# A change to a kernel

A Trainium2 kernel in Tile. Each change is traced through the code before it is run; then its result is given, and at the end why.

## The inputs

From the reference program:

~~~python
D_MODEL = 1024
BATCH = 1
SEQ = 512
DEPTH = 2
HEAD_DIM = 64
N_Q_HEADS = 8
N_KV_HEADS = 2
GQA_GROUP = N_Q_HEADS // N_KV_HEADS
ATTN_WIDTH = N_Q_HEADS * HEAD_DIM
KV_WIDTH = N_KV_HEADS * HEAD_DIM
N_CONV_GROUPS = 8
CONV_WIDTH = N_CONV_GROUPS * HEAD_DIM
MIX_WIDTH = ATTN_WIDTH + CONV_WIDTH
CONV_K = 3
WINDOW = 128
BLOCK = 128
D_FF = 2816
NORM_EPS = 1e-6
Q_END = ATTN_WIDTH
K_END = Q_END + KV_WIDTH
V_END = K_END + KV_WIDTH
CB_END = V_END + CONV_WIDTH
CC_END = CB_END + CONV_WIDTH
CH_END = CC_END + CONV_WIDTH
IN_WIDTH = CH_END
kernel_name = "hybrid_macaron_swa_shortconv"
_drawn_inputs = setup_inputs
def setup_inputs(seed: int = 0) -> dict:
    key = jax.random.key(seed)
    ks = jax.random.split(key, 20)
    f32 = jnp.float32
    def w(k, shape, fan_in):
        return jax.random.normal(k, shape, f32) * (fan_in ** -0.5)
    def gain(k, shape):
        return 1.0 + 0.05 * jax.random.normal(k, shape, f32)
    return {
        "x": jax.random.normal(ks[0], (BATCH, SEQ, D_MODEL), f32),
        "ffn1_norm": gain(ks[1], (DEPTH, D_MODEL)),
        "ffn1_wg": w(ks[2], (DEPTH, D_MODEL, D_FF), D_MODEL),
        "ffn1_wu": w(ks[3], (DEPTH, D_MODEL, D_FF), D_MODEL),
        "ffn1_wd": w(ks[4], (DEPTH, D_FF, D_MODEL), D_FF),
        "mix_norm": gain(ks[5], (DEPTH, D_MODEL)),
        "w_in": w(ks[6], (DEPTH, D_MODEL, IN_WIDTH), D_MODEL),
        "conv_w": w(ks[7], (DEPTH, CONV_K, CONV_WIDTH), CONV_K),
        "attn_sink": 0.5 * jax.random.normal(ks[8], (DEPTH, N_Q_HEADS), f32),
        "w_out": w(ks[9], (DEPTH, MIX_WIDTH, D_MODEL), MIX_WIDTH),
        "ffn2_norm": gain(ks[10], (DEPTH, D_MODEL)),
        "ffn2_wg": w(ks[11], (DEPTH, D_MODEL, D_FF), D_MODEL),
        "ffn2_wu": w(ks[12], (DEPTH, D_MODEL, D_FF), D_MODEL),
        "ffn2_wd": w(ks[13], (DEPTH, D_FF, D_MODEL), D_FF),
        "final_norm": gain(ks[14], (D_MODEL,)),
    }
def setup_inputs(seed=0):
    import zlib
    import numpy as np
    out = dict(_drawn_inputs(seed))
    spreads = {}
    factors = {'attn_sink': 5.274}
    for name, (base, spread) in spreads.items():
        noise = np.random.default_rng([zlib.crc32(name.encode()), seed]).standard_normal(out[name].shape)
        drawn = base * np.exp(spread * noise) if base else spread * noise
        out[name] = __import__('jax').numpy.asarray(drawn.astype(out[name].dtype))
    for name, factor in factors.items():
        out[name] = (out[name] * factor).astype(out[name].dtype)
    return out
~~~

## The kernel

This version passes the check below. Parts that the changes do not touch are left out, as marked.

~~~python
from contextlib import ExitStack, nullcontext
import concourse.bass as bass
import concourse.tile as tile
from concourse import mybir
from concourse.masks import make_identity
from concourse._compat import with_exitstack
F32 = mybir.dt.float32
F32R = mybir.dt.float32r
BF16 = mybir.dt.bfloat16
I32 = mybir.dt.int32
U16 = mybir.dt.uint16
AF = mybir.ActivationFunctionType
ALU = mybir.AluOpType
P = 128
D = 1024
S = 512
DEPTH = 2
HD = 64
NH = 8
NKV = 2
FF = 2816
KC = D // P
NT = S // P
EPS = 1e-6
FAR = -3.0e38
H = S // 2
INNER = (
    ("p", 0), ("w", 1), ("d", (0,)), ("w", 3), ("w", 5), ("w", 7), ("w", 9), ("s", (3, 5, None)),
    ("d", (1,)), ("s", (7, 9, 2)),
)
FIRST = INNER[:1] + INNER[1:]
LAST = INNER[:-3] + (("s", (1, 3, None)), ("s", (5, 7, None)), ("d", (9, 10)))
FORMS = ("a11", "a12", "s2", "s3", "s1", "a22", "s4")
EARLY = ("a11", "a12", "s3", "s2", "a22", "s1", "s4")
SCORES_AT = (3, 4, 5, 6, 10, 8, 9, 12)
TURN_AT = (5, None, None, None, 12, None, None, 14)
SEND_AT = (None, 5, 6, 7, None, 9, 10, None)
JOIN_AT = (None, 8, 9, 10, None, 12, 13, None)
VALUES_AT = (7, 10, 11, 13, 14, 14, 15, 16)
WARM = 3
XT_TAGS = ("sc", "aux", "aux", "mm", "sc", "sc", "aux", "aux")
OPEN = 3
SPLIT_AHEAD = 3
LOAD_AHEAD = 4
CHAINS = (
    ("x", "b11", True), ("w", "b21", True), ("x", "t2", False), ("y", "t3", True),
    ("x", "t1", False), ("y", "t4", False), ("x", "b22", False),
)
SHARES = (
# ... lines 50 to 52 left out
CHAINS_EARLY = (
    ("x", "b11", True), ("w", "b21", True), ("y", "t3", True), ("x", "t2", False),
    ("y", "t4", False), ("x", "t1", False), ("z", "b22", True),
)
SHARES_EARLY = (
# ... lines 58 to 60 left out
PAIRS = ((0, 1), (2, 3), (4, 5), (6, 7), (8, 9))
PAIRS_FIRST = ((0, 1), (4, 5), (2, 3), (6, 7), (8, 9))
THREES = ((0, 1, 2), (3, 4, 10), (5, 6, 8), (7, 9, 13), (11, 12, 14))
THREES_EARLY = ((0, 1, 2), (3, 4, 11), (5, 6, 8), (7, 9, 10), (12, 13, 14))
EXTRA = (("b21+",), ("t1", "t2+"), ("b22", "t4", "t3+"), ("t1+", "t4+"), ("b22+",), (), ())
EXTRA_EARLY = (
    ("t3", "t3+"), ("t2",), ("t4", "t1", "t2+"), ("b22", "t4+", "t1+"), ("b22+",), (), (),
)
ENDS_EARLY = ((1, (0, 0)), (4, (1, 0)), (5, (1, 1)), (6, (0, 1)))
# ... lines 70 to 89 left out
):
    nc = tc.nc
    pe, act, dve = (mybir.EngineType.PE, mybir.EngineType.Activation, mybir.EngineType.DVE)
    const = ctx.enter_context(tc.tile_pool(name="const", bufs=1))
    xpool = ctx.enter_context(tc.tile_pool(name="xpool", bufs=1))
    wpool = ctx.enter_context(tc.tile_pool(name="wpool", bufs=1))
    work = ctx.enter_context(tc.tile_pool(name="work", bufs=1))
    ps = ctx.enter_context(tc.tile_pool(name="ps", bufs=1, space=bass.MemoryType.PSUM))
    def psum(tag, shape, name):
        return ps.tile(shape, F32, tag=tag, bufs={"mm": 4, "sc": 2, "aux": 2}[tag], name=name)
    def g2(name, dt=F32, shape=(P, S)):
        return work.tile(list(shape), dt, tag="g2", bufs=11, name=name)
    def g8(name, dt=F32R, shape=(P, 2, 2, S)):
        return work.tile(list(shape), dt, tag="g8", bufs=4, name=name)
    def behind(*those):
        stack = ExitStack()
        for one in those:
            if one is not None:
                stack.enter_context(tc.issue_after(one.ins))
        return stack
    def parts_of(name):
        t = g8(name)
        return t[:, 0], t[:, 1]
    def stock(name, dt=F32, shape=(P, KC, P)):
        return wpool.tile(list(shape), dt, tag="raw", bufs=8, name=name)
    def both(name, dt=F32R, shape=(P, 2, KC // 2, H)):
        t = xpool.tile(list(shape), dt, tag="xf", bufs=8, name=name)
        return t[:, 0], t[:, 1]
    def small(name, n=NT, dt=F32):
        return work.tile([P, n], dt, tag="small", bufs=16, name=name)
    def f32(ap):
        return ap.bitcast(F32)
    zero = const.tile([P, S], BF16, name="zero")
    nc.vector.memset(zero, 0.0)
    idle = psum("sc", [P, S], "idle")
    def spin(n, into=idle):
        for _ in range(n):
            nc.tensor.matmul(into, zero[:, :P], zero, start=True, stop=True)
    spin(WARM)
    NROW = KC + 24
    rows = [work.tile([n, P], F32, tag=f"rows{n}", bufs=1, name=f"rows{n}") for n in (KC, NROW - KC)]
    sink = const.tile([P, DEPTH * NH], F32, name="sink")
    def load_rest():
        nc.sync.dma_start(rows[1], conv_w.rearrange("l k (c p) -> (l k c) p", p=P))
        nc.sync.dma_start(sink, attn_sink.rearrange("l h -> (l h)").partition_broadcast(P))
    ident = const.tile([P, P], F32, name="ident")
    make_identity(nc, ident)
    ones = const.tile([P, P], F32, name="ones")
    nc.gpsimd.memset(ones, 1.0)
    ones_r = const.tile([P, P], F32R, name="ones_r")
    nc.gpsimd.tensor_copy(ones_r, ones)
    par = const.tile([P, NROW], F32, name="par")
    def turn_rows(i):
        n = rows[i].shape[0]
        rp = psum("aux", [P, n], f"par_ps{i}")
        nc.tensor.transpose(rp, rows[i], ident[:n, :n])
        nc.scalar.copy(par[:, KC * i : KC * i + n], rp)
    def conv_of(l, k, c):
        at = KC + 12 * l + 4 * k + c
        return par[:, at : at + 1]
    units = []
    order = []
    raw_of, split_of = {}, {}
    beside, spare = set(), set()
    state = {"raw": 0, "split": 0, "group": 0, "late": None}
    def add_unit(*unit):
        units.append(unit)
        return len(units) - 1
    def rows_of(src, k0, kc, col, wide):
        return src[k0 * P : (k0 + kc) * P, col : col + wide].rearrange("(k p) n -> p k n", p=P)
    def load(r, n, a, b):
        if n in beside:
            for i, (src, k0, kc, col, wide) in enumerate(units[n]):
                state["load"] = nc.sync.dma_start(
                    r[:, :, i * wide : (i + 1) * wide], rows_of(src, k0, kc, col, wide)
                )
            return
        src, k0, _, col, wide = units[n][0]
        state["load"] = nc.sync.dma_start(r[:, a:b, :], rows_of(src, k0 + a, b - a, col, wide))
    def need_raw(u):
        while state["raw"] <= min(u, len(units) - 1):
            n = state["raw"]
            _, _, kc, _, wide = units[n][0]
            if n in spare:
                if n - 1 not in spare:
                    state["spare"] = both(f"raw_{n}", F32, (P, 2, kc, wide))
                r = state["spare"][n - 1 in spare]
            else:
                room = g2 if kc == 1 else stock
                r = room(f"raw_{n}", shape=(P, kc, wide * (2 if n in beside else 1)))
            if n >= OPEN:
                with behind(state["load"] if kc == 1 or n in spare else None):
                    load(r, n, 0, kc)
            for more in () if n in beside else units[n][1:]:
                nc.gpsimd.dma_start(out=r, in_=rows_of(*more), accum_op=ALU.add)
            raw_of[n] = r
            state["raw"] += 1
    def split(hi, lo, raw, eng=nc.vector):
        cast = nc.scalar.copy(hi, raw)
        state["sub"] = eng.tensor_sub(lo, raw, f32(hi))
        return cast
    def split_far(hi, lo, raw):
        nc.scalar.activation(lo, raw, AF.Copy, scale=-1.0)
        state["cast"] = nc.scalar.copy(hi, raw)
        return nc.gpsimd.dma_start(out=f32(lo), in_=raw, accum_op=ALU.add)
    def need_split(g):
        while state["split"] <= min(g, len(order) - 1):
            n = state["split"]
            u, what = order[n]
            far = what == "far"
            if what in (None, "wide", "far"):
                need_raw(u if far else u + LOAD_AHEAD)
                raw = raw_of.pop(u)
            else:
                what, h, how, at = what
                last = {"a11": 0, "a12": 2, "s2": 1, "s3": 3, "s1": 1, "a22": 4, "s4": 2}[what]
                if at in (PAIRS, PAIRS_FIRST):
                    need_raw(u + max(at[last][h], at[2][h]) + LOAD_AHEAD)
                else:
                    need_raw(u + at[last][h] + 2 * LOAD_AHEAD - 1)
                a11, s1, a12, s3, a22 = (raw_of.get(u + at[i][h]) for i in range(5))
                if what == "s2":
                    late = state["late"] if h else None
                    late = state["sub"].ins if h == 2 else late
                    late = state["weight"].ins if at is THREES_EARLY or how == "next" else late
                    late = state["gate"].ins if how == "first" else late
                    with tc.issue_after(late) if late else nullcontext():
# ... lines 217 to 219 left out
            hi = wpool.tile(shape, F32R, tag="wh", bufs=4, name=f"wh_{n}")
            lo = wpool.tile(shape, F32R, tag="wl", bufs=4, name=f"wl_{n}")
# ... lines 222 to 247 left out
    def take_split(ahead=SPLIT_AHEAD):
        n = state["group"]
        ahead = min(ahead, 2) if n < 8 else ahead
        state["group"] += 1
        need_split(n + ahead)
        return n, *split_of.pop(n)
    def group(rhs, between=None, own=None, order=range(KC), tag="mm"):
        n, hi, lo = own or take_split()
        acc = psum(tag, [P, S], f"acc_{n}")
        order = order[: len(rhs)]
        first, last = order[0], order[-1]
# ... lines 259 to 272 left out
    def by_hand():
        state["region"] = tc.manual_schedule(engines={pe})
        state["region"].__enter__()
    def by_itself():
        state["region"].__exit__(None, None, None)
# ... lines 278 to 313 left out
    def down(acts, blocks, open_):
        last = len(blocks) - 1
        def products(acc, t, i, wh, wl):
            tok = slice(t * P, (t + 1) * P)
            ah, al = acts[blocks[i]]
            for k in range(2):
                for n, (a, w) in enumerate(((ah, wh), (al, wh), (ah, wl))):
                    nc.tensor.matmul(
# ... lines 322 to 324 left out
                        start=i + k + n == 0 and fresh[t],
                        stop=i == last and k == 1 and n == 2,
                        skip_group_check=not fresh[t],
                    )
        for o in range(2):
# ... lines 330 to 333 left out
            ]
            for i in range(last + 1):
                _, wh, wl = take_split()
                for t in range(NT):
                    products(accs[t], t, i, wh, wl)
                    if i == last:
                        yield t, o, accs[t]
    def plan():
        def plain(wg, wu, b):
            for w in (wg, wu):
                for j in range(2):
                    order.append((add_unit((w, 0, KC, (2 * b + j) * P, P)), None))
        def seven(at, how, wide=2):
            u = len(units)
            parts = (((0, 0),), ((1, 0), (1, 1)), ((0, 1),), ((1, 0), (0, 0)), ((1, 1),))
            place = PAIRS if wide == 2 else THREES_EARLY if how == "early" else THREES
            place = PAIRS_FIRST if how == "first" else place
            for n in range(5 * wide):
                i, h = next((i, row.index(n)) for i, row in enumerate(place) if n in row)
                add_unit(*(at(o, j, h) for o, j in parts[i]))
            forms = EARLY if how == "early" else FORMS
            order.extend((u, (what, h, how, place)) for what in forms for h in range(wide))
        def ffn(wg, wu, wd, stages):
            for what, b in stages:
                if what == "p" and stages is FIRST:
                    plain(wg, wu, b)
                elif what == "p":
                    for k in range(0, KC, 2):
                        u = add_unit(*((w, k, 2, 2 * b * P, 2 * P) for w in (wg, wu)))
                        beside.add(u)
                        order.append((u, None))
                if what == "w":
                    seven(
                        lambda o, j, h: ((wg, wu)[o], KC // 2 * j + 2 * h, 2, 2 * b * P, S),
                        {1: "first", 3: "next"}.get(b) if stages is FIRST else None,
                    )
                if what == "s":
                    def at(o, j, h):
                        k = 2 * b[2] + j if h == 2 else 2 * b[j] + 2 * h
                        return wd, k, 1 if h == 2 else 2, o * S, S
                    seven(
                        at,
                        "early" if (what, b) == stages[-1] else "share",
                        2 if b[2] is None else 3,
                    )
                if what != "d":
                    continue
                end = (what, b) == stages[-1]
                for half in range(2):
                    for k in b:
                        u = add_unit((wd, 2 * k, 2, half * S, S))
                        if b == (1,):
                            spare.add(u)
                        if half == 0 or not end or stages is not LAST:
                            order.append((u, "wide"))
        for l in range(DEPTH):
            ffn(ffn1_wg[l], ffn1_wu[l], ffn1_wd[l], INNER if l else FIRST)
            for c in MIX_COLS:
                for j in range(2):
                    order.append((add_unit((w_in[l], 0, KC, (2 * c + j) * P, P)), None))
            seven(
                lambda o, j, h: (w_out[l], KC // 2 * j + 2 * h, 2, o * S, S), "early"
            )
            spare.update((len(units) - 2, len(units) - 1))
            ffn(ffn2_wg[l], ffn2_wu[l], ffn2_wd[l], INNER if l + 1 < DEPTH else LAST)
    MIX_COLS = (2, 0, 1, 5, 7, 3, 6, 8, 4)
    plan()
    stream_of = [xpool.tile([P, 2, S], F32, tag=f"x{n}", name=f"x{n}") for n in range(4)]
    def xt(t, o):
        return stream_of[2 * o + t // 2][:, t % 2, :]
    def junk(name):
        return work.tile([P, S], BF16, tag="junk", bufs=1, name=name)
    eps = const.tile([P, 1], F32, name="eps")
    nc.gpsimd.memset(eps, EPS)
    def newton(out, guess, mean):
        nc.vector.tensor_mul(out, guess, guess)
        nc.vector.scalar_tensor_tensor(mean, mean, -0.5, out, op0=ALU.mult, op1=ALU.mult)
        nc.vector.scalar_tensor_tensor(out, mean, 1.5, guess, op0=ALU.add, op1=ALU.mult)
    class First:
        def __init__(self):
            self.inv = None
            self.y = const.tile([P, NT], F32, name="y")
            self.half_y = const.tile([P, NT], F32, name="half_y")
            self.xs = [g8(f"xs_{n}", F32, (P, KC // 2, S)) for n in range(2)]
            hs = [
                [
                    xpool.tile([P, KC // 2, S], F32R, tag="xf", bufs=8, name=f"h{n}_{o}")
                    for n in "hl"
                ]
                for o in range(2)
            ]
            self.h = [tuple(p[:, k, :] for p in hs[o]) for o in range(2) for k in range(4)]
            self.seven = Seven(self.xs, room_g8, "0", sent=True)
            self.make, self.forms = self.seven.make, self.seven.forms
            places = {
                f"b{o + 1}{t + 1}": tuple(p[:, :, t * H : (t + 1) * H] for p in hs[o])
# ... lines 430 to 434 left out
        def take(self, c, src):
            g = par[:, c : c + 1]
            hi, lo = self.h[c]
            nc.scalar.activation(hi, src, AF.Copy, scale=g)
            nc.vector.scalar_tensor_tensor(lo, src, g, f32(hi), op0=ALU.mult, op1=ALU.subtract)
        def groups(self, n, accs):
            accs = list(accs)
            parts = first_parts()
            while len(accs) < n:
                due = len(accs) == OPEN
                accs.append(
                    group(self.h, lambda k, hi, lo: due and k == 4 and self.factors(parts))
                )
            return accs
        def factors(self, parts):
            sp = psum("aux", [P, S], "ssq")
            for n, part in enumerate(parts):
                nc.tensor.matmul(sp, ones_r, part, start=n == 0, stop=n == 1)
            self.inv = g2("inv")
            nc.scalar.copy(self.inv, sp)
    class Norm:
        def __init__(self, i, gain, mixing, tags):
            self.i, self.row, self.mixing, self.tags = i, gain, mixing, list(tags)
            self.ss = small(f"ss_{i}", 2 * NT)
            self.seen = [0, 0]
            self.later = self.added = self.more = self.y = None
            if mixing:
                self.h = None
                return
            self.full = None
        def begin(self):
            self.gain = [g2(f"gain_{self.i}_{o}") for o in range(2)]
            for o in range(2):
                nc.sync.dma_start(
                    self.gain[o], self.row[o * S : (o + 1) * S].partition_broadcast(P)
                )
        def rooms(self):
            if self.mixing:
                self.half = lambda k, t: [z[:, t * H : (t + 1) * H] for z in self.h[k]]
                self.parts = [
                    [
                        xpool.tile([P, KC // 2, S], F32R, tag="xf", bufs=8, name=f"h{n}_{self.i}_{o}")
# ... lines 477 to 505 left out
        def stage(self, half):
# ... lines 507 to 518 left out
            def scale_rows(o):
# ... lines 520 to 530 left out
                self.waiting.append((half, o, xns))
            def more(one):
                with behind(one):
                    scale_rows(1)
# ... lines 535 to 540 left out
        def pull(self):
            if not self.waiting:
                return
            half, o, xns = self.waiting.pop(0)
            for t, xn in enumerate(xns):
                self.turn(2 * half + t, o, xn)
        def turn(self, t, o, xn):
# ... lines 548 to 561 left out
            def rest():
                self.turned = nc.vector.tensor_sub(lo, tp, f32(hi))
            def keep():
                if not self.mixing:
                    nc.scalar.copy(self.full[o][:, :, tok], tp)
            if self.later is None:
                rest()
                keep()
            elif o:
                self.later.extend(((rest, "added"), (keep, "guess")))
            else:
                rest()
                self.later.append((keep, "guess"))
        def go_on(self):
            for do, behind_ in self.later:
                with behind(getattr(self, behind_)):
                    do()
            self.later = None
    class Seven:
        def __init__(self, full, room, name, far=(), extra=None, sent=False):
            self.sent = sent
            self.full, self.room, self.name, self.forms, self.sums = full, room, name, {}, None
            self.far, self.extra, self.more = far, extra, None
            self.places = {}
        def make(self, *names):
            for what in names:
                if what in self.forms:
                    continue
                if what[-1] == "+":
                    self.make_extra(what)
                    continue
                hi, lo = self.places.get(what) or both(f"f{what}_{self.name}")
                self.forms[what] = (hi, lo)
                fresh = what in ("t2", "t3") and not self.sums
                if fresh:
                    self.sums = self.room(self.name)
                src = self.source(what, self.full, self.sums, fresh)
                (split_far if what in self.far else split)(hi, lo, src)
        def make_extra(self, what):
            if not self.extra:
                return
            t = g2(f"fx{what[:-1]}_{self.name}", F32R, (P, 2, H))
            self.forms[what] = hi, lo = t[:, :1], t[:, 1:]
            fresh = what in ("t2+", "t3+") and not self.more
            if fresh:
                t = g2(f"sx_{self.name}", F32, (P, 2, H))
                self.more = t[:, :1], t[:, 1:]
            split(hi, lo, self.source(what[:-1], self.extra, self.more, fresh))
        def source(self, what, full, sums, fresh):
            b11, b12, b21, b22 = (
                full[j][:, :, t * H : (t + 1) * H] for j in range(2) for t in range(2)
            )
            if fresh:
                nc.vector.tensor_sub(sums[0], b12, b22)
            if what == "t2":
                nc.vector.tensor_sub(sums[1], sums[0], b11)
            if what == "t1":
                nc.vector.tensor_sub(b12, b11, b12)
            if what == "t4" and self.sent:
                nc.gpsimd.dma_start(out=sums[1], in_=b21, accum_op=ALU.add)
            elif what == "t4":
                nc.vector.tensor_add(sums[1], sums[1], b21)
            direct = {"b11": b11, "b21": b21, "b22": b22, "t1": b12}.get(what)
            return sums[0 if what == "t3" else 1] if direct is None else direct
    def room_g8(name):
        t = g8(f"sums_{name}", F32, (P, 2, KC // 2, H))
        return t[:, 0], t[:, 1]
    def room_form(name):
        return both(f"sums_{name}", F32)
# ... lines 631 to 635 left out
    def load_x(tp, c0, n, queue=nc.sync):
        half, j = divmod(c0, NT)
        queue.dma_start(
            xin[2 * half + tp][:, :, j * P : (j + n) * P],
            x[0, 2 * tp * P : 2 * (tp + 1) * P, c0 * P : (c0 + n) * P].rearrange(
                "(t p) d -> p t d", p=P
            ),
        )
# ... lines 644 to 664 left out
    def turn_x(c):
        half, j = divmod(c, NT)
        tps[c] = psum(XT_TAGS[c], [P, S], f"xt_{c}")
        for t in range(NT):
            nc.tensor.transpose(
                tps[c][:, t * P : (t + 1) * P],
                xin[2 * half + t // 2][:, t % 2, j * P : (j + 1) * P],
                ident,
            )
    def copy_x(c, eng=nc.vector):
        x_ = norm.xs[c // 4][:, c % 4, :]
        g = par[:, c : c + 1]
        if eng is nc.scalar:
            eng.activation(x_, tps[c], AF.Copy, scale=g)
        else:
            eng.tensor_scalar(x_, tps[c], g, None, op0=ALU.mult)
    def squares(n):
        for t in range(2):
            at = n // 2 * NT + n % 2 * 2 + t
            nc.scalar.activation(
                junk(f"xsq_{n}_{t}"), xin[n][:, t, :], AF.Square, accum_out=s8[:, at : at + 1]
            )
    first = [
        tuple(wpool.tile([P, KC, P], F32R, tag=f"w{p}", bufs=4, name=f"w{p}_{n}") for p in "hl")
# ... lines 689 to 691 left out
    def own(n, a, b):
        hi, lo = first[n]
        split(hi[:, a:b, :], lo[:, a:b, :], (r0, r1, r2)[n][:, a:b, :])
# ... lines 695 to 697 left out
        hi, lo = first[n]
# ... lines 699 to 755 left out
    def first_parts():
# ... lines 757 to 766 left out
        for n, part in enumerate((yh, yl)):
            d = g2(f"diag_{n}", F32R, (P, NT, P))
            nc.vector.tensor_mul(
                d,
# ... lines 771 to 775 left out
    bias_f = const.tile([P, NH * P], F32, name="bias")
    bias = bias_f.bitcast(BF16).rearrange("p (h k) -> p h k", h=NH)
    def begin_bias():
        di = g2("dist_i", I32, (P, 2 * P))
        nc.gpsimd.iota(di, pattern=[[-1, 2 * P]], base=P, channel_multiplier=1)
        return di
    def make_bias(di):
        df = g2("dist", F32, (P, 2 * P))
        m0 = g2("mask0", F32, (P, 2 * P))
        m1 = g2("mask1", F32, (P, 2 * P))
        with behind(state["sub"]):
            nc.vector.tensor_copy(df, di)
        nc.vector.tensor_scalar(m0, df, 0.0, FAR, op0=ALU.is_lt, op1=ALU.mult)
        nc.vector.tensor_scalar(m1, df, float(P), FAR, op0=ALU.is_ge, op1=ALU.mult)
        nc.vector.tensor_add(m0, m0, m1)
        return df, m0
    def bias_of(heads, df, m0):
        for h in heads:
            with behind(state["sub"]):
                nc.vector.scalar_tensor_tensor(
                    bias[:, h, :], df, -(2.0 ** -(h + 1)), m0, op0=ALU.mult, op1=ALU.add
                )
    def stream(accs, wh, wl, xh, xl, h, start, norm=None, last=1):
        wide = 1 if h == 2 else 2
        for u in range(2):
            tok = slice(u * P, (u + 1) * P)
            for k in range(wide):
                for i, (x_, w) in enumerate(((xh, wh), (xl, wh), (xh, wl))):
                    nc.tensor.matmul(
                        accs[u],
                        x_[:, k if h == 2 else 2 * h + k, tok],
                        w[:, k, :],
                        start=start and h + k + i == 0,
                        stop=h == last and k == wide - 1 and i == 2,
                        skip_group_check=not start,
                    )
            if norm:
                norm.pull()
    def share(
        ops, by, between=None, soon=None, after=None, each=lambda: None, w=None, kept=(), held=False
    ):
        accs = {}
        chains, shares = (CHAINS_EARLY, SHARES_EARLY) if after else (CHAINS, SHARES)
        for step, (acc, operand, start) in enumerate(chains):
            ops.make(operand)
            if after and step == 4:
                by_hand()
            if acc == "w" and w:
                accs[acc], start = w, False
            if start:
                tag = {"x": "mm", "y": "sc", "w": "aux", "z": "mm"}[acc]
                accs[acc] = [psum(tag, [P, S], f"{acc}_{ops.name}_{m}") for m in range(2)]
            end = 2 if ops.extra else 1
            for h in range(end + 1):
                if h == 2:
                    ops.make(operand + "+")
                xh, xl = ops.forms[operand + "+" * (h == 2)]
                held_back = {(5, end): ("guess", "scaled"), (6, end): ("turned",)} if after else {}
                with behind(*(getattr(after, n) for n in held_back.get((step, h), ()))):
                    _, wh, wl = take_split(SPLIT_AHEAD - 1 if after and step >= 4 else SPLIT_AHEAD)
                if after and (step, h) == (6, 0):
                    after.later = []
                stream(accs[acc], wh, wl, xh, xl, h, start, after if step == 6 else None, end)
                each()
                if soon:
                    ops.make(*soon.get((step, h), ()))
                if h < end or step in kept:
                    continue
                for o, t, sign in shares[step]:
                    for m in range(2):
                        part = xt(2 * t + m, o)
                        with behind(after.scaled) if after and step == 5 else nullcontext():
                            added = nc.vector.scalar_tensor_tensor(
                                part, accs[acc][m], by * sign, part, op0=ALU.mult, op1=ALU.add
                            )
                        if after and (step, (o, t)) in ENDS_EARLY:
                            after(2 * t + m, o)
                        if after and step == 6 and m:
                            after.added = added
                            if not after.mixing:
                                after.go_on()
            if ops.extra:
                ops.make(*(EXTRA_EARLY if after else EXTRA)[step])
            elif not soon:
                with behind(state["weight"] if held else None):
                    ops.make(*[chains[n][1] for n in {1: (4,), 2: (6, 5)}.get(step, ())])
            if between:
                between(step)
        return accs
    def going_on(accs):
        where = {(0, 0): "w", (0, 1): "y", (1, 0): "x"}
        return {(2 * t + m, o): accs[n][m] for (t, o), n in where.items() for m in range(2)}
    def ahead(ops, at):
        return lambda step: ops.make(*at.get(step, ()))
    def ffn(norm, stages, whole, after=None, late=None):
        acts = {}
        first = stages is FIRST
        def forms_on(step):
            names = {0: ("t3",), 1: ("t1",), 2: ("t4",)}.get(step, ())
            with behind(state["cast"], state["sub"]):
                norm.make(*names)
        def plain(b):
            gates = []
            def gate(acc):
                t = g2(f"gate_{whole}_{b}_{len(gates)}")
                nc.vector.tensor_mul(t, acc, norm.inv)
                nc.scalar.activation(t, t, AF.Silu)
                gates.append(t)
            hi, lo = parts_of(f"a_{whole}_{b}")
            def up(j, acc):
                t = gates[j]
                state["gate"] = nc.vector.tensor_mul(t, acc, t)
                split(hi[:, j, :], lo[:, j, :], t)
# ... lines 889 to 901 left out
            def apart(half, ups):
                src = ups.rearrange("p t n -> p (t n)").bitcast(U16)
                src = src.rearrange("p (n z) -> p z n", z=2)
                with tc.issue_after(state["cast"].ins):
                    for z in range(2):
                        nc.scalar.copy(room[:, z, half * S : (half + 1) * S], src[:, z])
            def send(z):
                with tc.issue_after(load_seen.ins):
                    nc.sync.dma_start_transpose(
                        room[:, 2 + z].rearrange("p (g q) -> p g q", q=P), room[:, z]
                    )
            def join(n):
                joined.append(g2(f"act_{name}_{n}"))
                dst = joined[n].bitcast(U16).rearrange("p (t q z) -> p z t q", q=P, z=2)
                with tc.issue_after(state["cast"].ins):
                    for z in range(2):
                        turned = room[:, 2 + z].rearrange("p (t n q) -> p n t q", n=2, q=P)
                        nc.scalar.copy(dst[:, z], turned[:, n])
            def part(n):
                if not n:
                    acts[b] = both(f"a_{name}", shape=(P, 2, 2, S))
                hi, lo = (a[:, n, :] for a in acts[b])
                with tc.issue_after(state["cast"].ins):
                    nc.scalar.copy(hi, joined[n])
                with tc.issue_after(state["sub"].ins):
                    nc.vector.tensor_sub(lo, joined[n], f32(hi))
# ... lines 928 to 958 left out
        def winograd2(b, at, between=None):
# ... lines 960 to 967 left out
            def apart(t):
                planes.append(g2(f"pl_{name}_{t}", U16, (P, 2, S)))
                src = ups[t].bitcast(U16).rearrange("p (n z) -> p z n", z=2)
                with tc.issue_after(state["cast"].ins):
                    for z in range(2):
                        nc.scalar.copy(planes[t][:, z, :], src[:, z, :])
            def send(t):
                if not turned:
                    turned[0] = xpool.tile([P, 2 * NT, S], U16, tag="xf", bufs=8, name=f"pt_{name}")
                with tc.issue_after(state["load"].ins):
                    nc.sync.dma_start_transpose(
                        turned[0][:, :, t * P : (t + 1) * P],
                        planes[t].rearrange("p z n -> p (z n)"),
                    )
            def by(t):
                return norm.y[:, t : t + 1]
            def silu(t, src):
                nc.scalar.activation(
                    gates[t], src, AF.Silu, scale=1.0 if norm.y is None else by(t)
                )
            def times(t):
                if norm.y is None:
                    nc.vector.tensor_mul(ups[t], ups[t], gates[t])
                else:
                    nc.vector.scalar_tensor_tensor(
                        ups[t], ups[t], by(t), gates[t], op0=ALU.mult, op1=ALU.mult
                    )
            def keep(what, u, src):
                kept[what, u] = g2(f"{what}_{name}_{u}")
                nc.scalar.copy(kept[what, u], src)
            for step, (acc, operand, start) in enumerate(CHAINS):
# ... lines 999 to 1003 left out
                for h in range(2):
                    _, wh, wl = take_split()
                    stream(accs[acc], wh, wl, xh, xl, h, start)
                    for u in range(2):
# ... lines 1008 to 1028 left out
                        if step == 6:
                            gates[2 + u] = g2(f"gate_{name}_{2 + u}")
                            silu(2 + u, out)
                            times(2 + u)
# ... lines 1033 to 1036 left out
            def join(n):
                c, z = divmod(n, 2)
                room = raw_act(b)[:, 2 * c : 2 * c + 2, :].bitcast(U16)
                with tc.issue_after(state["cast"].ins):
                    nc.scalar.copy(
                        room.rearrange("p c (n z) -> p c z n", z=2)[:, :, z, :],
                        turned[0][:, NT * z + 2 * c : NT * z + 2 * c + 2, :],
                    )
            def part(c):
                acts[b + c] = both(f"a_{name}_{c}", shape=(P, 2, 2, S))
                with tc.issue_after(state["cast"].ins):
                    split(*acts[b + c], raws[b][:, 2 * c : 2 * c + 2, :])
            gap = 1 if then in "dw" else 2
            start = 6 + 2 * gap
            if then == "s" and stages[-1][0] == "s":
                gap, start = 1, 10
            plan = [(1 + n, send, n) for n in range(NT)]
            plan += [(start + gap * n, join, n) for n in range(4)]
            for c in range(2):
                if b + c not in seventh:
                    plan.append((60 if b == 1 else 23 + 3 * c, part, c))
            for tick, do, n in plan:
                pending.setdefault(clock[0] + tick, []).append(lambda do=do, n=n: do(n))
        def shared(b):
            lo, hi, x_ = b
            extra = None
            if x_ in raws or x_ is not None and x_ - 1 in raws:
                pair = x_ if x_ in raws else x_ - 1
                at = 2 * (x_ - pair)
                extra = [raws[pair][:, at + j : at + j + 1, :] for j in range(2)]
            full = [raw_act(lo), raw_act(hi)]
            far = ("b22",) if x_ is None else ("t1", "b22")
            return Seven(full, room_form, f"s_{whole}_{lo}", far=far, extra=extra)
        def raw_act(b):
            if b not in raws:
                raws[b] = g8(f"raw_a_{whole}_{b}", F32, (P, KC // 2, S))
            return raws[b]
        def turns():
            clock[0] += 1
            for do in pending.pop(clock[0], ()):
                do()
        sevens = [b for what, b in stages if what == "s"]
        seventh = {b + j for lo, hi, _ in sevens for b in (lo, hi) for j in (0, 1)}
        seventh |= {x_ for _, _, x_ in sevens}
        raws = {}
        pending = {}
        clock = [0]
        w, open_ = None, {}
        for i, (what, b) in enumerate(stages):
            final = i + 1 == len(stages)
            if final and after:
                after.begin()
            if what == "w" and stages[i + 1][0] == "s":
                ops = shared(sevens[0])
                winograd2(b, i, ahead(ops, {3: ("b11",), 4: ("b21",), 5: ("t2",), 6: ("t3",)}))
            elif what == "w":
                winograd2(b, i, forms_on if first and b == 1 else None)
            if what == "s" and b == sevens[0]:
                then = shared(sevens[1])
                sums = ("t3", "t2") if stages[-1] == ("s", sevens[1]) else ("t2", "t3")
                soon = {3: ("b11",), 4: ("b21",), 5: sums[:1], 6: sums[1:]}
                if then.extra and stages[i + 1][0] == "d":
                    soon = {3: ("b11",), 6: ("b21", "b11+", "b21+", "t3")}
                elif then.extra:
                    soon[6] += ("b11+", "b21+")
                soon = ahead(then, soon)
                goes_on = stages[i + 1][0] == "d"
                accs = share(ops, 0.5, soon, each=turns, kept=(1, 5, 6) if goes_on else (1,), held=first)
                w = accs["w"]
                open_ = going_on(accs) if goes_on else {}
            elif what == "s":
                accs = share(
                    then,
                    0.5,
                    each=turns,
# ... lines 1112 to 1127 left out
            for n, (t, o, acc) in enumerate(down(acts, b, open_)):
                if w and any(acc is z for z in w):
                    continue
                by = norm.half_y[:, t : t + 1] if first and b == (0,) else 0.5
                nc.vector.scalar_tensor_tensor(
                    xt(t, o), acc, by, xt(t, o), op0=ALU.mult, op1=ALU.add
                )
            if b == (0,) and late:
                late(pending, clock[0])
    class Finale:
        def __init__(self, open_):
            self.open = open_
            self.y = [[xt(t, half) for half in range(2)] for t in range(NT)]
            self.w = [[], []]
            self.gain = []
        def widen(self, half, pairs):
            for i in range(pairs):
                if half == 0:
                    _, hi, lo = take_split()
                else:
                    u = len(units) - pairs + i
                    need_raw(u)
                    hi, lo = both(f"ww_{i}", shape=(P, 2, 2, S))
                    split(hi, lo, raw_of.pop(u))
                self.w[half].extend((hi[:, k, :], lo[:, k, :]) for k in range(2))
        def products(self, rhs, half, t, c0, wide):
            fresh = (t, half) not in self.open
            acc = psum("mm", [P, wide], f"end_{half}_{t}_{c0}") if fresh else self.open[t, half]
# ... lines 1156 to 1170 left out
        def close(self, acc, half, t, c0, ssq):
            wide = acc.shape[1]
            y = self.y[t][half][:, c0 : c0 + wide]
            nc.vector.scalar_tensor_tensor(y, acc, 0.5, y, op0=ALU.mult, op1=ALU.add)
            sq = junk(f"ysq_{half}_{t}_{c0}")
            nc.scalar.activation(sq[:, :wide], y, AF.Square, accum_out=ssq)
            if half == 0:
                nc.gpsimd.tensor_mul(y, y, self.gain[half][:, c0 : c0 + wide])
        def guess(self, t, ssq, rest):
            r = small(f"r_end{t}", 1)
            nc.scalar.activation(r, ssq, AF.Abs_reciprocal_sqrt, scale=1.0 / D, bias=rest)
            return r
        def mend(self, t, ssq, rest, r):
            v, y = (small(f"{n}_end{t}", 1) for n in "vy")
            nc.vector.scalar_tensor_tensor(v, ssq, 1.0 / D, rest, op0=ALU.mult, op1=ALU.add)
            newton(y, r, v)
            return y
        def root(self, t, ssq, rest):
            return self.mend(t, ssq, rest, self.guess(t, ssq, rest))
        def down(self, rhs):
# ... lines 1191 to 1205 left out
            def factor(t, ssq):
                return self.root(t, ssq, done[:, t : t + 1])
            def scale(t, by, h):
                y = self.y[t][h]
                if h:
                    nc.vector.scalar_tensor_tensor(
                        y, y, by, self.gain[h], op0=ALU.mult, op1=ALU.mult
                    )
                else:
                    nc.scalar.activation(y, y, AF.Copy, scale=by)
                cols = slice(h * S, (h + 1) * S)
                queue = nc.scalar if h == 0 and t == NT - 1 else nc.sync
                queue.dma_start(out[0, t * P : (t + 1) * P, cols], y)
            def piece(t, c0, wide):
                ssq = small(f"ssq_end{t}_{c0}", 1)
                self.close(self.products(rhs, 1, t, c0, wide), 1, t, c0, ssq)
                return ssq
# ... lines 1223 to 1242 left out
    def mix(l, norm, after):
# ... lines 1244 to 1273 left out
            def __init__(self, n, g):
                self.n, self.g = n, g
                self.far = SEND_AT[NT * g + n]
                self.name = f"{l}_{n}_{g}"
                self.lo = 0 if n else P
# ... lines 1279 to 1324 left out
            def apart(self):
                src = self.p.bitcast(U16).rearrange("p h (b k z) -> p z h b k", b=2, z=2)
                self.planes = rooms.pop(0)()
                with tc.issue_after(state["cast"].ins):
                    for z in range(2):
                        nc.scalar.copy(
                            self.planes[:, z].rearrange("p (b h k) -> p h b k", b=2, h=4), src[:, z]
                        )
            def send(self):
                self.back = self.p.rearrange("p h k -> p (h k)").bitcast(U16)
                self.back = self.back.rearrange("p (z n) -> p z n", z=2)
                with tc.issue_after(state["load"].ins):
                    for z in range(2):
                        nc.sync.dma_start_transpose(
                            self.back[:, z].rearrange("p (g q) -> p g q", q=P), self.planes[:, z]
                        )
# ... lines 1341 to 1388 left out
        def half_of(name, half, make):
            def room():
                if not half:
                    shared_rooms[name] = make(name)
                return shared_rooms[name][:, half]
            return room
        def in_g8(name):
            return g8(name, U16, (P, 2, 2, KC * P))
        def in_xf(name):
            return xpool.tile([P, 2, 2, KC * P], U16, tag="xf", bufs=8, name=name)
# ... lines 1399 to 1401 left out
        def attend(step, what=(VALUES_AT, TURN_AT, SEND_AT, SCORES_AT)):
            stages = {VALUES_AT: "values", TURN_AT: "turn", SEND_AT: "send", SCORES_AT: "scores"}
            done = None
            for at in what:
                for unit, own in zip(todo, at):
                    if own == step:
                        done = getattr(unit, stages.get(at, "join"))() or done
            return done
        def amid(k, hi, lo):
            if k == KC - 2:
                attend(3)
        evens, odds = (
            xpool.tile([P, NH // 2, S], F32R, tag="xf", bufs=8, name=f"q{n}_{l}") for n in "eo"
# ... lines 1415 to 1429 left out
        def product():
            return group(norm.h, own=take_split(SPLIT_AHEAD - 1))
        def go_on():
            nonlocal step
            last = attend(step)
            step += 1
            with tc.issue_after(last.ins) if last else nullcontext():
                need_split(state["group"] - 1 + SPLIT_AHEAD)
            attend(step - 1, (JOIN_AT,))
        for pair in range(2):
# ... lines 1440 to 1468 left out
        share(ops, 1.0, soon={(0, 1): ("t3",), (1, 0): ("t2",), (1, 1): ("t1", "t4")}, after=after)
        state["late"] = None
    def stages_of(i):
        mixing = i % 3 == 1
        gain = (ffn1_norm, mix_norm, ffn2_norm)[i % 3][i // 3]
        return Norm(i, gain, mixing, ("aux", "aux", "sc", "sc") * 2)
    def bias_later(pending, now):
        di = begin_bias()
        parts = []
        pending.setdefault(now + 8, []).append(lambda: parts.extend(make_bias(di)))
        for n in range(4):
            pending.setdefault(now + 9 + n, []).append(
                lambda n=n: bias_of(range(2 * n, 2 * n + 2), *parts)
            )
# ... lines 1483 to 1489 left out
_INS = [
# ... lines 1491 to 1493 left out
_OUTS = [((1, 512, 1024), "float32")]
def kernel(**inputs):
# ... lines 1496 to 1502 left out
    for name in _INS:
        a = _np.ascontiguousarray(inputs[name])
        arrays[f"in_{name}_dram"] = a
        args.append(nc.dram_tensor(f"in_{name}_dram", a.shape, _mybir.dt.from_np(a.dtype), kind="ExternalInput").ap())
    for i, (shape, dtype) in enumerate(_OUTS):
        dt = _mybir.dt.from_np(_np.dtype(dtype))
        args.append(nc.dram_tensor(f"out_{i}_dram", shape, dt, kind="ExternalOutput").ap())
# ... lines 1510 to 1514 left out
~~~

## The check

Each version is built for the chip and then run in the instruction-level simulator with its race detector on. The run must end, and the outputs must be finite and agree with the reference within bounds. A version can fail by a data race, a semaphore race, a deadlock, NaN or inf, wrong values, a read of memory that it has not written, or a refusal by the build. The simulator fills memory that was never written with NaN and refuses most reads of bytes that still belong to an earlier tile. Tile gives a tile its slot at its first write; tiles of one tag take their slots in the order in which the code first writes them, while other ready work may be reordered; a deadlock over slots is found when the kernel is built. The race detector takes semaphore waits and drains, with what follows from them, as order. Queue order serves between TensorE's matmuls and transposes, except in the row-tile case below; on another engine it does not order a compute instruction's write after an earlier compute instruction's read, whatever the distance. It also counts as data races, when nothing orders them, two engines on one PSUM bank and 32-partition quadrant, reads included; two matmuls from different row tiles of one tiling mode into one bank and quadrant; and two Pool instructions in which different Q7 cores both read or both write the same 16 partitions, the cores being counted from each operand's start partition. A wait on an engine's compute instruction covers its earlier compute instructions. Most reads of SBUF or PSUM bytes last written under another tensor's name are refused, padding included.

## Change 1, to the kernel above

~~~diff
--- before.py
+++ after.py
@@ -26,10 +26,10 @@
 H = S // 2
 INNER = (
     ("p", 0), ("w", 1), ("d", (0,)), ("w", 3), ("w", 5), ("w", 7), ("w", 9), ("s", (3, 5, None)),
-    ("d", (1,)), ("s", (7, 9, 2)),
+    ("s", (7, 9, 1)),
 )
 FIRST = INNER[:1] + INNER[1:]
-LAST = INNER[:-3] + (("s", (1, 3, None)), ("s", (5, 7, None)), ("d", (9, 10)))
+LAST = INNER[:-2] + (("s", (1, 3, None)), ("s", (5, 7, None)), ("d", (9, 10)))
 FORMS = ("a11", "a12", "s2", "s3", "s1", "a22", "s4")
 EARLY = ("a11", "a12", "s3", "s2", "a22", "s1", "s4")
 SCORES_AT = (3, 4, 5, 6, 10, 8, 9, 12)
@@ -150,7 +150,7 @@
     units = []
     order = []
     raw_of, split_of = {}, {}
-    beside, spare = set(), set()
+    beside, spare = set(), {}
     state = {"raw": 0, "split": 0, "group": 0, "late": None}
     def add_unit(*unit):
         units.append(unit)
@@ -171,14 +171,13 @@
             n = state["raw"]
             _, _, kc, _, wide = units[n][0]
             if n in spare:
-                if n - 1 not in spare:
+                if not spare[n]:
                     state["spare"] = both(f"raw_{n}", F32, (P, 2, kc, wide))
-                r = state["spare"][n - 1 in spare]
+                r = state["spare"][spare[n]]
             else:
-                room = g2 if kc == 1 else stock
-                r = room(f"raw_{n}", shape=(P, kc, wide * (2 if n in beside else 1)))
+                r = stock(f"raw_{n}", shape=(P, kc, wide * (2 if n in beside else 1)))
             if n >= OPEN:
-                with behind(state["load"] if kc == 1 or n in spare else None):
+                with behind(state["load"] if n in spare else None):
                     load(r, n, 0, kc)
             for more in () if n in beside else units[n][1:]:
                 nc.gpsimd.dma_start(out=r, in_=rows_of(*more), accum_op=ALU.add)
@@ -353,6 +352,8 @@
                 add_unit(*(at(o, j, h) for o, j in parts[i]))
             forms = EARLY if how == "early" else FORMS
             order.extend((u, (what, h, how, place)) for what in forms for h in range(wide))
+            if wide == 3:
+                spare.update({u: 0, u + 1: 1, u + 10: 0, u + 11: 1})
         def ffn(wg, wu, wd, stages):
             for what, b in stages:
                 if what == "p" and stages is FIRST:
@@ -369,8 +370,8 @@
                     )
                 if what == "s":
                     def at(o, j, h):
-                        k = 2 * b[2] + j if h == 2 else 2 * b[j] + 2 * h
-                        return wd, k, 1 if h == 2 else 2, o * S, S
+                        k = 2 * (b[2] + j) if h == 2 else 2 * b[j] + 2 * h
+                        return wd, k, 2, o * S, S
                     seven(
                         at,
                         "early" if (what, b) == stages[-1] else "share",
@@ -382,8 +383,6 @@
                 for half in range(2):
                     for k in b:
                         u = add_unit((wd, 2 * k, 2, half * S, S))
-                        if b == (1,):
-                            spare.add(u)
                         if half == 0 or not end or stages is not LAST:
                             order.append((u, "wide"))
         for l in range(DEPTH):
@@ -394,7 +393,7 @@
             seven(
                 lambda o, j, h: (w_out[l], KC // 2 * j + 2 * h, 2, o * S, S), "early"
             )
-            spare.update((len(units) - 2, len(units) - 1))
+            spare.update({len(units) - 2: 0, len(units) - 1: 1})
             ffn(ffn2_wg[l], ffn2_wu[l], ffn2_wd[l], INNER if l + 1 < DEPTH else LAST)
     MIX_COLS = (2, 0, 1, 5, 7, 3, 6, 8, 4)
     plan()
@@ -600,12 +599,13 @@
         def make_extra(self, what):
             if not self.extra:
                 return
-            t = g2(f"fx{what[:-1]}_{self.name}", F32R, (P, 2, H))
-            self.forms[what] = hi, lo = t[:, :1], t[:, 1:]
+            hi, lo = (
+                g2(f"fx{what[:-1]}{n}_{self.name}", F32R, (P, 2, H)) for n in "hl"
+            )
+            self.forms[what] = hi, lo
             fresh = what in ("t2+", "t3+") and not self.more
             if fresh:
-                t = g2(f"sx_{self.name}", F32, (P, 2, H))
-                self.more = t[:, :1], t[:, 1:]
+                self.more = [g2(f"sx{n}_{self.name}", F32, (P, 2, H)) for n in range(2)]
             split(hi, lo, self.source(what[:-1], self.extra, self.more, fresh))
         def source(self, what, full, sums, fresh):
             b11, b12, b21, b22 = (
@@ -796,17 +796,16 @@
                     bias[:, h, :], df, -(2.0 ** -(h + 1)), m0, op0=ALU.mult, op1=ALU.add
                 )
     def stream(accs, wh, wl, xh, xl, h, start, norm=None, last=1):
-        wide = 1 if h == 2 else 2
         for u in range(2):
             tok = slice(u * P, (u + 1) * P)
-            for k in range(wide):
+            for k in range(2):
                 for i, (x_, w) in enumerate(((xh, wh), (xl, wh), (xh, wl))):
                     nc.tensor.matmul(
                         accs[u],
                         x_[:, k if h == 2 else 2 * h + k, tok],
                         w[:, k, :],
                         start=start and h + k + i == 0,
-                        stop=h == last and k == wide - 1 and i == 2,
+                        stop=h == last and k == 1 and i == 2,
                         skip_group_check=not start,
                     )
             if norm:
@@ -1060,10 +1059,8 @@
         def shared(b):
             lo, hi, x_ = b
             extra = None
-            if x_ in raws or x_ is not None and x_ - 1 in raws:
-                pair = x_ if x_ in raws else x_ - 1
-                at = 2 * (x_ - pair)
-                extra = [raws[pair][:, at + j : at + j + 1, :] for j in range(2)]
+            if x_ is not None:
+                extra = [raws[x_][:, 2 * j : 2 * j + 2, :] for j in range(2)]
             full = [raw_act(lo), raw_act(hi)]
             far = ("b22",) if x_ is None else ("t1", "b22")
             return Seven(full, room_form, f"s_{whole}_{lo}", far=far, extra=extra)
@@ -1077,7 +1074,7 @@
                 do()
         sevens = [b for what, b in stages if what == "s"]
         seventh = {b + j for lo, hi, _ in sevens for b in (lo, hi) for j in (0, 1)}
-        seventh |= {x_ for _, _, x_ in sevens}
+        seventh |= {x_ + j for _, _, x_ in sevens if x_ is not None for j in (0, 1)}
         raws = {}
         pending = {}
         clock = [0]
@@ -1095,10 +1092,8 @@
                 then = shared(sevens[1])
                 sums = ("t3", "t2") if stages[-1] == ("s", sevens[1]) else ("t2", "t3")
                 soon = {3: ("b11",), 4: ("b21",), 5: sums[:1], 6: sums[1:]}
-                if then.extra and stages[i + 1][0] == "d":
+                if then.extra:
                     soon = {3: ("b11",), 6: ("b21", "b11+", "b21+", "t3")}
-                elif then.extra:
-                    soon[6] += ("b11+", "b21+")
                 soon = ahead(then, soon)
                 goes_on = stages[i + 1][0] == "d"
                 accs = share(ops, 0.5, soon, each=turns, kept=(1, 5, 6) if goes_on else (1,), held=first)
~~~

### Trace

1. The hunks in order.
 - `INNER` loses `("d", (1,))`, and its last stage becomes `("s", (7, 9, 1))`. `LAST` slices `[:-2]`.
 - `spare` becomes a dict that gives the half of an `xf` tile.
 - `need_raw` drops the one-chunk raws in `g2` and uses `stock`.
 - `seven` marks u, u+1, u+10 and u+11 as spare when `wide == 3`.
 - `at` gives two chunks at `2 * (b[2] + j)`.
 - The spare mark of the `d` units goes, and the `w_out` marks are rewritten.
 - `make_extra` takes two `g2` tiles per form and two for the sums.
 - `stream` always runs two chunks.
 - `shared` takes four chunks of `raws[x_]`. `seventh` gains x_ and x_+1. `soon` has one branch.

2. Coverage. D_FF 2816 is 11 blocks of 256. `INNER` now has `p` 0, `d` (0,), `s` (3,5) for 3 to 6, and `s` (7,9,1) for 7 to 10 plus 1 and 2, so each block is contracted once. `INNER` has nine entries, so `INNER[:-2]` ends at `("w", 9)`, as the old ten-entry `[:-3]` did. `LAST` is unchanged: block 0, then 1 to 4, 5 to 8, 9 and 10.

3. Do extra weights and activations agree? For h == 2, j=0 gives k = 2, rows of chunks 2 and 3 (block 1), and j=1 gives k = 4 (block 2). `join` in `winograd2` fills `raw_act(b)[:, 2 * c : 2 * c + 2, :]` with block b+c. `extra = [raws[x_][:, 2 * j : 2 * j + 2, :] ...]` gives block 1 and block 2. They match. `raws[1]` exists before `shared(sevens[1])` runs, because the joins of w1 are only ticks after that stage.

4. Shapes. An extra slice is [P,2,256]. `fx...` and `sx...` are (P, 2, H), which is 2 x 256 x 4 = 2048 bytes, exactly the (P,S) F32 slot of `g2`. `stream` reads `x_[:, k ...]` for k 0 and 1 and `w[:, k, :]` for kc = 2. The start flag is at h+k+i == 0, and the stop flag at h == last, k == 1, i == 2, with `end` 2. Each chain with `start` True opens and closes once.

5. Is anything of blocks 1 and 2 lost or counted twice? `part` runs only for `b + c not in seventh`, and `seventh` has 1 and 2, so no `acts[1]` is made. The only `d` in `INNER` is (0,), so nothing reads it. A None third entry is skipped, and `LAST` still has 1 to 8.

6. The passage from the first share to the second. `stages[i + 1][0]` is "s", so `goes_on` is false, `kept=(1,)`, and only `w` stays open in its two `aux` banks. `LAST` takes this route too, but the closing there rests on the code: steps 5 and 6 reach `for o, t, sign in shares[step]` and add x and y into the stream. `w` is continued by `if acc == "w" and w`. The arguments of the second call are partly left out. Its x takes `mm`, y `sc`, z `mm`: 4 + 2 + 2 banks, within the pools.

7. Is `raw_a_9` written before `b21` and `t3` read it? With `then == "s"` and a last stage "s", the joins come 10 to 13 ticks after w9, and `each` ticks twice per step, 14 in the first share. `soon` puts `b21` and `t3` after step 6, tick 14. `b11` at step 3 reads `raw_a_7`. Is its slot free? `g8` has four slots for 1, 3, 5, 7, and all of `ops`' forms are made by step 2 (ticks 5 and 6), so 3 and 5 are released before tick 10. `raw_a_1` stays held, as the extra needs it.

8. Spare pairs. u, u+1 and u+10, u+11 are consecutive, so `spare[n]` 0 makes `both(..., (P, 2, 2, 512))`, 8192 bytes, equal to an `xf` slot, and the next takes half 1 of it. `w_out`'s last two give 0 and 1. Both halves are written by their own DMA before use, and u+10 gets its gpsimd accumulate as a same-tile access that Tile orders.

9. Does `xf` (8 slots) jam? Pair A (u, u+1) is asked for when the first share splits s3 h1: 7 + 4 = 11, one past its ten units, around step 2. Live or pending there: sums, t2, t3, t1, t4, b22, `pt_`, A, which is eight, and t2 is released after step 2 of that share. `acts[1]` is no longer there. Transposes of w9 are at ticks 1 to 4, ahead of A on the sync queue. In the last share, step 0 asks for pair B (5 + 7 = 12 passes 10 and 11): b11, b21, sums, t3, A, B are six, and t2 makes seven. At step 2 b11 and b21 are gone; sums, A, B, t2, t3, t4, t1 are seven, and b22 is made only after step 3. The four `h` tiles of a mixing norm follow from step 6 on, when t2, t4 and sums are finished. `rooms` is partly left out. No holder waits on a later request.

10. Does `stock` (8 slots) jam? Units 2 to 9 fill all eight. Unit 12 is asked for at a12 h0. `THREES_EARLY` has s3 as 7, 9, 10 and s3 follows a12, so 12 takes the slot of 7 and 13 that of 9. Unit 14 is new here: units 5, 6, 8 wait for s4, and 2 may wait too, if s2 lives there. It can take the slot of 12 after a22 h0, which reads only unit 12 and precedes a22 h2, the reader of 14. Units 15 onwards follow by 13 and 14. Splits run on ACT, DVE or gpsimd and do not sit behind the blocked sync DMA. The in-place work of s2 and s4 is partly left out in `need_split`; a release of a22's raw at its own split is what the printed `last` table suggests.

11. `g2` (11 slots). After share one: b11+ 2, b21+ 2, gain 2. Step 0 adds sx0 and t3+ 2: nine. After step 3: gain 2, sx 2, t2+ 2, t4+ 2, t1+ 2: ten, with the older ones released by TensorE. After step 4: gain 2, t1+ 2, b22+ 2 and perhaps four rows of the norm (partly left out): ten, t4+ having been consumed. The five one-chunk raws no longer use this tag. A wait there is on earlier matmuls, so it ends.

12. In-place order of the sums. `EXTRA_EARLY` makes t3+ (fresh, writes sums[0]), t2+ (writes sums[1] from sums[0] and b11), then t4+ (adds b21), then t1+ (overwrites b12), then b22+. b12 is read by the fresh subtraction first. Each tile is written before it is read.

13. Weighing. No space total moves, as every tag keeps its slot size and count. Indices and contraction sets agree. The riskiest new access is unit 14's load into a full `raw` tag; it closes on the a22 h0 split, which needs only unit 12. The rest of the risk is slot order in the left-out lines. The forecast is a pass.

Verdict before the run: it passes the check (chance of passing: 77 in 100).

### Result

The version passed the check.

## Why change 1 passed

A near version read memory that it had not written, or went out of bounds:

~~~text
RuntimeError: Attempt to read data for sbuf tensor raw_a_0_9_2087 (id: 366) accessed memory that's potentially conflicting with
  - raw_a_0_3_1310 (line 103, id: 227)
~~~

From that version to this one:

~~~diff
--- before.py
+++ after.py
@@ -1093,8 +1093,6 @@
                 sums = ("t3", "t2") if stages[-1] == ("s", sevens[1]) else ("t2", "t3")
                 soon = {3: ("b11",), 4: ("b21",), 5: sums[:1], 6: sums[1:]}
-                if then.extra and stages[i + 1][0] == "d":
+                if then.extra:
                     soon = {3: ("b11",), 6: ("b21", "b11+", "b21+", "t3")}
-                elif then.extra:
-                    soon[6] += ("b11+", "b21+")
                 soon = ahead(then, soon)
                 goes_on = stages[i + 1][0] == "d"
~~~

The easiest place to break was the timing of the first read of `raw_a_9`. With `("d", (1,))` gone from `INNER`, `stages[i + 1][0]` at the first share is "s". The near version keeps the test for "d", so it falls to the `elif` with `soon = {3: ("b11",), 4: ("b21",), 5: sums[:1], 6: sums[1:]}`.

`turns` ticks twice per step, so step 4 ends at tick 10. The joins of w9 start at `gap, start = 1, 10` and run at ticks 10 to 13. `b21` reads all four chunks of `raw_a_9` after only the first join, which wrote one 16-bit half of two chunks. The rest still holds the earlier tile. The message names exactly that pair: `raw_a_0_9` read over `raw_a_0_3`.

With `if then.extra:`, `b21` and `t3` come after step 6, tick 14, when all four joins are written. In the kernel before the change, the `d` stage made the first branch true and protected the same read. The deciding rule, that most reads of another tile's bytes are refused, comes from the check and the message. The tick counts come from the code.

On a chip. No chip run of this version is shown, and a pass in the simulator leaves that open.

The trace in hindsight. Step 7 decided it: joins at 10 to 13 against `b21` after step 6, tick 14, which is what the near version's run confirms. Step 9 is false in "asked for when the first share splits s3 h1: 7 + 4 = 11, one past its ten units": s3 h0 already reaches 6 + 4 = 10, the first unit of the pair, and 11 is its second unit, two past the last index 9. The split runs three groups ahead, so s3 h0, the seventh form, is asked for before the stream of step 1 h1, which comes before tick 4. That also makes "ahead of A on the sync queue" false for the last transpose of w9: its `send` at tick 4 is put behind `state["load"]`, which is by then the load of the pair's first unit. The slot argument is not upset by this: sums, b11, b21, t2, t3, `pt_` and A are at most seven there, so that load has a free slot. Step 13 called unit 14's load the riskiest access; the near run shows a failure at the read of step 7 instead. Steps 9, 10 and 11 leaned on left-out lines of `rooms`, `need_split` and `scale_rows`; the pass settles their doubts about a build deadlock.

To carry over. When a stage is removed from a schedule table, re-evaluate every condition that looks at the next stage, and recount in ticks whether each early-made operand still comes after the last deferred write of its source.
